# A change to a kernel

A Trainium2 kernel in raw Bass. Each change is traced through the code before it is run; then its result is given, and at the end why.

## The inputs

From the reference program:

~~~python
D_MODEL = 1024
BATCH = 1
SEQ = 2048
DEPTH = 1
D_MIX = D_MODEL
HEAD_DIM = 64
D_A = D_MIX // 4
D_B = D_MIX // 4
D_C = D_MIX // 4
D_D = D_MIX - D_A - D_B - D_C
H_B = D_B // HEAD_DIM
H_C = D_C // HEAD_DIM
CONF_KERNEL = 31
LRU_CONV = 4
LRU_C = 8.0
SHORT_CONV = 3
LORA_W = 32
LORA_A = 32
LORA_G = 64
C_COLS = 3 * D_C + LORA_W + LORA_A + LORA_G
P_IN = 2 * D_A + 2 * D_B + C_COLS + 3 * D_D
RWKV_GN_EPS = 64e-5
N_EXPERTS = 64
TOP_K = 8
N_GROUPS = 8
TOPK_GROUPS = 4
E_PER_GROUP = N_EXPERTS // N_GROUPS
D_EXPERT = 256
D_SHARED = 256
ROUTED_SCALE = 2.5
MOE_BLOCK = 128
ALPHA = (2.0 * DEPTH) ** 0.25
BETA = (8.0 * DEPTH) ** -0.25
LN_EPS = 1e-5
kernel_name = "hybrid_conv_lru_rwkv7_shortconv_moe_deepnorm"
~~~

The reference program's inputs, by name, type and shape:

~~~text
x: float32 [1, 2048, 1024]
c: float32 [1, 1024]
w_mod: float32 [1, 1024, 6144]
b_mod: float32 [1, 6144]
w_in: float32 [1, 1024, 2688]
w_out: float32 [1, 1024, 1024]
conv_a: float32 [1, 31, 256]
conv_a_bias: float32 [1, 256]
ln_a_g: float32 [1, 256]
ln_a_b: float32 [1, 256]
conv_b: float32 [1, 4, 256]
conv_b_bias: float32 [1, 256]
w_rg: float32 [1, 4, 64, 64]
b_rg: float32 [1, 256]
w_ig: float32 [1, 4, 64, 64]
b_ig: float32 [1, 256]
lru_lambda: float32 [1, 256]
mu_c: float32 [1, 896]
w0: float32 [1, 256]
w_w2: float32 [1, 32, 256]
a0: float32 [1, 256]
w_a2: float32 [1, 32, 256]
w_g2: float32 [1, 64, 256]
k_k: float32 [1, 256]
k_a: float32 [1, 256]
r_k: float32 [1, 4, 64]
gn_g: float32 [1, 256]
gn_b: float32 [1, 256]
conv_d: float32 [1, 3, 256]
ln1_g: float32 [1, 1024]
ln1_b: float32 [1, 1024]
w_router: float32 [1, 1024, 64]
e_bias: float32 [1, 64]
w13: float32 [1, 64, 1024, 512]
w2: float32 [1, 64, 256, 1024]
ws13: float32 [1, 1024, 512]
ws2: float32 [1, 256, 1024]
ln2_g: float32 [1, 1024]
ln2_b: float32 [1, 1024]
~~~

## The kernel

This version passes the check below. Parts that the changes do not touch are left out, as marked.

~~~python
from contextlib import ExitStack
import concourse.bass as bass
from concourse import mybir
P = 128
D = 1024
DC = D // P
SEQ = 2048
TB = 512
NTB = SEQ // TB
NCH = TB // P
NPROJ = 2688
NPT = NPROJ // P
GRP = 3
NGRP = NPT // GRP
HALO_A, HALO_B, HALO_D = 30, 3, 2
NE = 64
TOPK = 8
NGR = 8
DE = 256
NBLK = 192
CAP = SEQ
LEVELS = [1, 2, 4, 8, 16, 32, 64]
ALPHA = 2.0 ** 0.25
# ... lines 24 to 30 left out
I32 = mybir.dt.int32
# ... lines 32 to 41 left out
class Count:
    seen = {}
    def __init__(self, sem, part):
        self.sem, self.n, self.part = sem, 0, (part, sem.name)
    def mark(self, key, by=1):
        self.n += by
        Count.seen[self.part, key] = self.n
        return by
    def at(self, key):
# ... lines 51 to 54 left out
def build(nc, t):
# ... lines 56 to 58 left out
    U2 = dram("u2_rows", (SEQ + P, D))
    X1 = dram("x1_rows", (SEQ, D))
# ... lines 61 to 67 stand in the diff
    lists_written = top.enter_context(nc.semaphore("lists_written"))
    def stage(tag):
        return [Count(h, tag) for h in handles]
    def need(eng, c, key):
        eng.wait_ge(c.sem, c.at(key))
    def stepper(eng, c):
        def do(ins, key=None, wait=True):
            ins.then_inc(c.sem, c.mark(key if key is not None else ("step", c.n)))
            if wait:
                eng.wait_ge(c.sem, c.n)
        return do
    def sb(stack, name, shape, dt=F32):
        return stack.enter_context(nc.sbuf_tensor(name, shape, dt))
    bank = [top.enter_context(nc.psum_tensor(f"bank{i}", [P, 512], F32)) for i in range(8)]
    ident = sb(top, "ident", [P, P])
    ones = sb(top, "ones", [P, P])
# ... lines 84 to 87 left out
    mix = ExitStack()
    def mb(name, shape, dt=F32):
        return sb(mix, name, shape, dt)
# ... lines 91 to 105 left out
    g1p1 = mb("g1p1", [P, D])
    sc2p1 = mb("sc2p1", [P, D])
    sh2r = mb("sh2r", [P, D])
    ln1g = mb("ln1g", [P, D])
    ln1b = mb("ln1b", [P, D])
# ... lines 111 to 115 left out
    pd = mb("pd", [P, 2, HALO_D + TB])
    yd = mb("yd", [P, 2, TB])
# ... lines 118 to 126 stand in the diff
    small = mb("small", [P, 64])
    rt = mb("rt", [P, 512])
    tw = mb("tw", [P, TOPK, 2], I32)
# ... lines 130 to 133 left out
    taken = [0]
    def cut(*dims):
        n = 1
        for d in dims:
            n *= d
        a = arena[:, taken[0]:taken[0] + n]
        taken[0] += n
        assert taken[0] <= ARENA, taken
        if len(dims) == 2:
            return a.rearrange("p (a b) -> p a b", a=dims[0])
        if len(dims) == 3:
            return a.rearrange("p (a b c) -> p a b c", a=dims[0], b=dims[1])
        return a
    def cvc(name, i=0):
        o, w = CV[name]
        assert i < w
# ... lines 150 to 156 stand in the diff
    crep = cut(DC, P)
    rows = [flat(kh), flat(bh), g1p1[:, :], sh2r[:, :], sc2p1[:, :], g2p1[:, :]]
    brow = [flat(x) for x in (*tmp[0:5], yd)]
    listpat = kr[0:NE + 1, :, :, :, :].rearrange("p a b c d -> p (a b c d)").bitcast(I32)
    with nc.Block() as block:
        @block.gpsimd
        def _(pool):
# ... lines 164 to 169 left out
            do(pool.affine_select(out=ident[:, :], in_=ident[:, :], compare_op=ALU.not_equal, fill=1.0, base=0,
                                  pattern=[[-1, P]], channel_multiplier=1))
            for j in range(4):
                m = maskf[:, j * P:(j + 1) * P]
                do(pool.affine_select(out=m, in_=m, compare_op=ALU.is_ge if j % 2 else ALU.is_gt, fill=0.0, base=0,
                                      pattern=[[1, P]], channel_multiplier=-1))
            for j, m in enumerate(LEVELS):
                nb = P // (2 * m)
                v = levm[:, j, :].rearrange("p (n h m) -> p n h m", h=2, m=m)[:, :, 1, :]
                do(pool.memset(v, 1.0))
                do(pool.affine_select(out=v, in_=v, compare_op=ALU.is_ge, fill=0.0, base=0,
                                      pattern=[[-2 * m, nb], [0, m]], channel_multiplier=1))
                do(pool.affine_select(out=v, in_=v, compare_op=ALU.is_ge, fill=0.0, base=m - 1,
                                      pattern=[[2 * m, nb], [0, m]], channel_multiplier=-1))
            for h in range(2):
                do(pool.memset(blk1[64 * h:64 * h + 64, 64 * h:64 * h + 64], 1.0))
                e = eye2[64 * h:64 * h + 64, :]
                do(pool.affine_select(out=e, in_=e, compare_op=ALU.not_equal, fill=1.0, base=0,
                                      pattern=[[-1, 64]], channel_multiplier=1))
            do(pool.memset(scan_keep[:, :].rearrange("p (c n) -> p c n", n=P)[:, :, 0:1], 0.0))
            do(pool.iota(iota_e[:, :, :], pattern=[[0, TOPK], [1, NE]], base=0, channel_multiplier=0,
                         allow_small_or_imprecise_dtypes=True))
# ... lines 192 to 216 left out
            def load(dst, src):
                act.dma_start(dst, src).then_inc(PL.sem, PL.mark("all", 16))
# ... lines 219 to 259 left out
        def _(dve):
# ... lines 261 to 268 left out
                        do(dve.tensor_scalar(rows[r], rows[r], 1.0, None, ALU.add), ("row", r))
# ... lines 270 to 283 left out
            do(dve.tensor_tensor(acc, acc, z, ALU.mult))
            do(dve.tensor_scalar(z, cv[:, o:o + 2], -1.0, 0.0, ALU.mult, ALU.max))
# ... lines 286 to 292 stand in the diff
    taken[0] = 0
    gm = cut(8, 4 * P)
    em = cut(8, P)
    xi = cut(8, P)
    xt = cut(8, P)
    pm = cut(8, P)
    rb = cut(8, P)
# ... lines 300 to 312 stand in the diff
    mask_u = maskf[:, :].bitcast(U32)
    TAIL = list(range(7, NPT))
    EVEN = lambda n: WE if n % 2 == 0 else WO
    with nc.Fori(0, NTB) as it:
      with nc.Block() as block:
        @block.sync
        def _(sp):
            sp.dma_start(ut, t["xt"][:, :, bass.ds(it * TB, TB)]).then_inc(XL.sem, 16)
# ... lines 321 to 327 left out
            sp.dma_start(ws13, t["ws13"].rearrange("(p c) n -> p c n", c=DC)).then_inc(SL.sem, 16)
            sp.dma_start(ws2, t["ws2"].rearrange("(p c) n -> p c n", c=2)).then_inc(SL.sem, 16)
            def load_rows(tt):
                c = (R0, R1)[tt % 2]
                sp.dma_start(xr[tt % 2], t["x"][bass.ds(it * TB + tt * P, P), :]).then_inc(c.sem, c.mark(tt, 16))
            for tt in range(2):
# ... lines 334 to 340 stand in the diff
                sp.dma_start(U2[bass.ds(it * TB + tt * P, P), :], u2).then_inc(ST.sem, ST.mark(("u2", tt), 16))
                need(sp, AC, ("ysh", tt))
# ... lines 343 to 348 stand in the diff
            def mark(mm, key):
                mm.then_inc(PE.sem, PE.mark(key))
# ... lines 351 to 496 left out
                mark(pe.matmul(bank[1 + ct][:, :], blk1[:, :], tmp[2][:, ct, :], start=True, stop=True), ("gnv", ct))
            need(pe, AC, "lasq")
# ... lines 499 to 517 stand in the diff
                    mm = pe.transpose(bank[2 + k // 4][:, (k % 4) * P:(k % 4 + 1) * P], v[:, :, k], ident[:, :])
                    if k % 4 == 3:
# ... lines 520 to 526 left out
                if tt == 0:
                    pe.wait_ge(SL.sem, 32)
# ... lines 529 to 535 left out
                for k in range(2):
                    mm = pe.transpose(bank[6][:, k * P:(k + 1) * P], v[:, :, k], ident[:, :])
                mark(mm, ("hst", tt))
# ... lines 539 to 545 stand in the diff
        def _(act):
            do = stepper(act, AC)
            def evac(n):
                need(act, PE, ("proj", n))
                src = bank[n % 4][:, :]
                if n < 7:
                    do(act.activation(pc[:, n, 1:1 + TB], src, ACT.Copy), ("evac", n), wait=False)
                elif n in (7, 9):
                    do(act.activation(ya[:, (n - 7) // 2, :], src, ACT.Sigmoid), ("evac", n), wait=False)
                elif n in (11, 12):
                    do(act.activation(xb[:, n - 11, HALO_B:], src, ACT.Copy), ("evac", n), wait=False)
                elif n in (13, 14):
                    do(act.activation(yb[:, n - 13, :], src, ACT.Gelu_apprx_tanh), ("evac", n), wait=False)
                elif n in (15, 16):
                    do(act.activation(yd[:, n - 15, :], src, ACT.Copy), ("evac", n), wait=False)
                elif n in (17, 18):
                    do(act.activation(pd[:, n - 17, HALO_D:], src, ACT.Copy), ("evac", n), wait=False)
# ... lines 563 to 608 left out
            for w in range(2):
# ... lines 610 to 623 left out
                for cc in range(2):
                    need(act, PE, ("wg", w, cc))
                    do(act.activation(pm[:, 4 * cc:4 * cc + 4, :].rearrange("p a b -> p (a b)"), bank[1 + cc][:, :], ACT.Copy,
                                      scale=-1.0), ("wg", w, cc), wait=False)
# ... lines 628 to 644 left out
            for ct in range(2):
                need(act, DV, ("laz", ct))
                do(act.activation(ya[:, ct, :], ya[:, ct, :], ACT.Silu, bias=cvc("ln_a_b", ct), scale=cvc("ln_a_g", ct)), "ya", wait=False)
            for tt in range(NCH):
                need(act, DV, ("var", tt))
                do(act.activation(small[:, 44:45], small[:, 41:42], ACT.Sqrt, bias=epsc[:, 0:1]), ("std", tt), wait=False)
                for k in range(2):
                    need(act, PE, ("u2t", tt, k))
                    do(act.activation(u2t[:, 4 * k:4 * k + 4, :].rearrange("p a b -> p (a b)"), bank[2 + k][:, :], ACT.Copy),
                       ("u2t", tt), wait=False)
# ... lines 655 to 659 left out
                do(act.activation(hs, bank[5][:, 0:256], ACT.Silu), ("silu", tt), wait=False)
                need(act, PE, ("hst", tt))
                do(act.activation(hst, bank[6][:, 0:256], ACT.Copy), ("hst", tt), wait=False)
                need(act, PE, ("ysh", tt))
# ... lines 664 to 670 stand in the diff
            v = lambda a: flat(a).rearrange("p (a b) -> p a b", b=P)
            krv = lambda j: kr[:, :, :, j, :].rearrange("p a b c -> p (a b) c")
            dve.wait_ge(XL.sem, 16)
            for c in range(DC):
                do(dve.tensor_scalar(ut[:, c, :], ut[:, c, :], sccol[:, c:c + 1], shcol[:, c:c + 1], ALU.mult, ALU.add), ("ut", c), wait=False)
            for j in (6, 0, 2, 4):
# ... lines 677 to 682 left out
                do(dve.tensor_copy(pclast[:, j:j + m], pc[:, j:j + m, TB]), wait=False)
# ... lines 684 to 840 left out
                do(dve.tensor_tensor(g, g, x, ALU.mult), "yc")
            need(dve, AC, "las")
# ... lines 843 to 871 stand in the diff
                gs, top, rep, keep = rt[:, 256:268], rt[:, 268:276], rt[:, 276:288], rt[:, 288:296]
                msk, slots, best, w8 = rt[:, 296:360], rt[:, 360:424], rt[:, 424:432], rt[:, 432:440]
# ... lines 874 to 912 left out
        def _(pool):
# ... lines 914 to 927 left out
            do(pool.tensor_copy(hid[:, :, 0:HALO_A], hid[:, :, TB:TB + HALO_A]), wait=False)
            do(pool.tensor_copy(xb[:, :, 0:HALO_B], xb[:, :, TB:TB + HALO_B]), wait=False)
            do(pool.tensor_copy(pd[:, :, 0:HALO_D], pd[:, :, TB:TB + HALO_D]), wait=False)
# ... lines 931 to 937 left out
            pool.wait_ge(lists_written, it * (16 * TOPK * NCH) + 16 * TOPK * NCH)
# ... lines 939 to 948 stand in the diff
    lists = sb(moe, "lists", [P, LST, 2], I32)
# ... lines 950 to 961 stand in the diff
        def _(pe):
            def mark(mm, key):
                mm.then_inc(PE.sem, PE.mark(key))
            mark(pe.matmul(bank[0][0:NE, 0:1], cum_sel[:, :], ones[:, 0:1], start=True, stop=True), "count")
            need(pe, DV, "has")
            mark(pe.matmul(bank[1][0:NE, 0:1], maskf[0:NE, P:P + NE], nb[:, 0:1], start=True, stop=True), "end")
            mark(pe.matmul(bank[2][0:NE, 0:1], maskf[0:NE, 0:NE], nb[:, 2:3], start=True, stop=True), "turn")
# ... lines 969 to 983 stand in the diff
        def _(dve):
# ... lines 985 to 993 left out
            do(dve.tensor_scalar(cmp[:, :], iob[:, :], nb[:, 1:2], None, ALU.is_ge), "cmp")
# ... lines 995 to 998 left out
            do(dve.tensor_copy(urow[:, 0:1], bank[5][0:1, 0:1]))
# ... lines 1000 to 1011 stand in the diff
            do(dve.tensor_copy(tab[:, :, PAR], r[3][:, :]))
            do(dve.tensor_scalar(tab[:, :, NEED], r[2][:, :], 1.0, None, ALU.add))
# ... lines 1014 to 1025 left out
    raw13 = sb(moe, "raw13", [P, 2, DC * 512])
    raw2 = sb(moe, "raw2", [P, 2, 2 * D])
    w13p = [sb(moe, f"w13_{n}", [P, 2 * DC, 512], F32R) for n in ("high", "low")]
    w2p = [sb(moe, f"w2_{n}", [P, 2 * 2, D], F32R) for n in ("high", "low")]
    xg = [sb(moe, f"xg{i}", [P, D]) for i in range(2)]
    xt_p = [[sb(moe, f"xt{i}_{n}", [P, DC, P], F32R) for n in ("high", "low")] for i in range(2)]
    hm = [sb(moe, f"hm{i}", [P, DE]) for i in range(2)]
    ht_p = [[sb(moe, f"ht{i}_{n}", [P, DE], F32R) for n in ("high", "low")] for i in range(2)]
    yo = [sb(moe, f"yo{i}", [P, D]) for i in range(2)]
# ... lines 1035 to 1037 left out
    PARTS = ((0, 0), (0, 1), (1, 0))
    def sem(name):
        return top.enter_context(nc.semaphore(name))
# ... lines 1041 to 1048 stand in the diff
    x_turned = sem("x_turned")
    xt_high = sem("xt_high")
    xt_low = sem("xt_low")
    h_ready = sem("h_ready")
    gate_ready = sem("gate_ready")
    hm_ready = sem("hm_ready")
    h_turned = sem("h_turned")
    ht_high = sem("ht_high")
    ht_low = sem("ht_low")
    y_ready = sem("y_ready")
    yo_d = sem("yo_d")
    yo_a = sem("yo_a")
# ... lines 1061 to 1066 stand in the diff
        def _(sp):
# ... lines 1068 to 1079 stand in the diff
                             LISTS[bass.ds(row, P), :]).then_inc(lists_loaded[1], 16)
# ... lines 1081 to 1089 stand in the diff
                sp.wait_ge(w2_loaded[q], pairs * 16)
            sp.sem_inc(loads_done, 1)
            sp.wait_ge(loads_done, 1)
            sp.drain()
# ... lines 1094 to 1161 stand in the diff
            n = act.value_load(used[0:1, 0:1], min_val=1, max_val=NBLK)
            with act.Fori(0, NBLK // 2) as i:
# ... lines 1164 to 1281 stand in the diff
            n = pool.value_load(used[0:1, 0:1], min_val=1, max_val=NBLK)
            pool.memset(zero[:, :], 0).then_inc(idx_ready, 1)
            pool.wait_ge(idx_ready, 1)
            for c in lists_loaded:
                pool.wait_ge(c, 8 * NBLK)
            pool.sem_clear(idx_ready)
            def places(dst, b):
                pool.tensor_copy(dst[:, 1:2], lists[:, bass.ds(b, 1), 0]).then_inc(idx_ready, 1)
                pool.wait_ge(idx_ready, 1)
            def gather(q):
                pool.tensor_tensor(gidx[q][:, 0:1], gidx[q][:, 1:2], zero[:, :], ALU.add).then_inc(idx_ready, 1)
                pool.wait_ge(idx_ready, 2)
                pool.indirect_dma_start(out=xg[q][:, :], out_offset=None, in_=U2[:, :],
                                        in_offset=bass.IndirectOffsetOnAxis(ap=gidx[q][:, 0:1], axis=0)).then_inc(x_gathered[q], 16)
# ... lines 1296 to 1352 left out
            def load(b, q):
                sp.dma_start(xa[:, q, :], X1[tile_rows(b), :]).then_inc(rows_in[q], 16)
                sp.dma_start(yy[:, q, :], YACC[tile_rows(b), :]).then_inc(rows_in[q], 16)
# ... lines 1356 to 1393 left out
                    def do(ins, wait=True):
                        ins.then_inc(own, 1)
                        n[0] += 1
                        if wait:
                            dve.wait_ge(own, n[0])
# ... lines 1399 to 1441 left out
~~~

## The check

Each version is built for the chip and then run in the instruction-level simulator with its race detector on. The run must end, and the outputs must be finite and agree with the reference within bounds. A version can fail by a data race, a semaphore race, a deadlock, NaN or inf, wrong values, a read of memory that it has not written, or a refusal by the build. The simulator fills memory that was never written with NaN and refuses most reads of bytes that still belong to an earlier tile.

## Change 1, to the kernel above

~~~diff
--- before.py
+++ after.py
@@ -61,7 +61,8 @@
     YACC = dram("y_acc", (SEQ + P, D))
     LISTS = dram("expert_lists", ((NE + 1) * CAP, 2), I32)
     names = ["pe_steps", "act_steps", "dve_steps", "pool_steps", "x_loaded", "w_even_loaded", "w_odd_loaded",
-             "params_loaded", "rows0_loaded", "rows1_loaded", "shared_w_loaded", "rows_stored", "shared_stored"]
+             "params_loaded", "rows0_loaded", "rows1_loaded", "shared_w_loaded", "u2_stored", "shared_stored",
+             "x1_even_stored", "x1_odd_stored"]
     handles = [top.enter_context(nc.semaphore(n)) for n in names]
     span = range(min(h.num for h in handles), max(h.num for h in handles) + 1)
     assert len(span) == len(handles)
@@ -118,9 +119,10 @@
     pc = mb("pc", [P, 7, 1 + TB])
     pclast = mb("pclast", [P, 7])
     tmp = [mb(f"tmp{i}", [P, 2, TB]) for i in range(7)]
-    kr = mb("kr", [P, 2, NCH, 2, P])
-    bh = mb("bh", [P, 2, TB])
-    kh = mb("kh", [P, 2, TB])
+    factors = mb("factors", [P, 8 * TB])
+    kr = factors[:, 0:4 * TB].rearrange("p (t c j n) -> p t c j n", t=2, c=NCH, j=2)
+    bh = factors[:, 4 * TB:6 * TB].rearrange("p (t n) -> p t n", t=2)
+    kh = factors[:, 6 * TB:8 * TB].rearrange("p (t n) -> p t n", t=2)
     state = mb("state", [P, 2, 64])
     s_in = mb("s_in", [P, 2, 64])
     dsc = mb("dsc", [P, 2, NCH, 2])
@@ -150,7 +152,7 @@
         return cv[:, o + i:o + i + 1]
     def flat(a):
         return a[:, :, :].rearrange("p a b -> p (a b)")
-    PE, AC, DV, PO, XL, WE, WO, PL, R0, R1, SL, ST, SS = stage("setup")
+    PE, AC, DV, PO, XL, WE, WO, PL, R0, R1, SL, ST, SS, X0, X1S = stage("setup")
     MC = 6 * D // 512
     taken[0] = 0
     wm = [cut(DC, 512) for _ in range(2)]
@@ -286,7 +288,7 @@
             do(dve.scalar_tensor_tensor(out=acc, in0=acc, scalar=2.0, in1=z, op0=ALU.mult, op1=ALU.add))
             do(dve.tensor_scalar(chalf[:, :], acc, 4.0, None, ALU.mult))
     nc.all_engine_barrier(sems_to_clear=span)
-    PE, AC, DV, PO, XL, WE, WO, PL, R0, R1, SL, ST, SS = stage("mix")
+    PE, AC, DV, PO, XL, WE, WO, PL, R0, R1, SL, ST, SS, X0, X1S = stage("mix")
     taken[0] = 0
     ut = cut(DC, TB)
     wb = [cut(DC, GRP * P) for _ in range(2)]
@@ -300,13 +302,13 @@
     tk = cut(2, 3, 256)
     rk = cut(4, P)
     phi = cut(4, 64)
-    taken[0] = 0
-    ws13 = cut(DC, 512)
+    ws13 = factors[:, :].rearrange("p (c n) -> p c n", c=DC)
+    taken[0] = DC * TB + DC * GRP * P
     ws2 = cut(2, D)
     xr = [cut(D) for _ in range(2)]
-    x1 = cut(D)
-    u2 = cut(D)
-    u2t = cut(DC, P)
+    x1 = [flat(tmp[0]), flat(tmp[1])]
+    u2 = flat(tmp[5])
+    u2t = flat(tmp[6]).rearrange("p (c n) -> p c n", c=DC)
     ysh = flat(tmp[2])
     hs = tmp[3][:, 0, 0:256]
     hst = tmp[3][:, 1, 0:256]
@@ -334,7 +336,7 @@
                 load_rows(tt)
             for tt in range(NCH):
                 need(sp, DV, ("x1", tt))
-                sp.dma_start(X1[bass.ds(it * TB + tt * P, P), :], x1).then_inc(ST.sem, ST.mark(("x1", tt), 16))
+                sp.dma_start(X1[bass.ds(it * TB + tt * P, P), :], x1[tt % 2]).then_inc((X0, X1S)[tt % 2].sem, (X0, X1S)[tt % 2].mark(tt, 16))
                 if tt + 2 < NCH:
                     load_rows(tt + 2)
                 need(sp, DV, ("u2", tt))
@@ -343,6 +345,8 @@
                 sp.dma_start(YACC[bass.ds(it * TB + tt * P, P), :], ysh).then_inc(SS.sem, SS.mark(tt, 16))
             sp.wait_ge(ST.sem, ST.n)
             sp.wait_ge(SS.sem, SS.n)
+            sp.wait_ge(X0.sem, X0.n)
+            sp.wait_ge(X1S.sem, X1S.n)
             sp.drain()
         @block.tensor
         def _(pe):
@@ -499,19 +503,25 @@
             for ct in range(2):
                 mm = pe.matmul(bank[3][:, :], ones[:, :], tmp[3][:, ct, :], start=(ct == 0), stop=(ct == 1))
             mark(mm, "lav")
-            for tt in range(NCH):
+            def project_out(tt):
                 ts = slice(tt * P, (tt + 1) * P)
                 if tt == 0:
                     need(pe, DV, "yc")
                     need(pe, AC, "ya")
                 else:
-                    need(pe, AC, ("ysh", tt - 1))
+                    need(pe, DV, ("outev", tt - 1))
                 mats = [ya[:, 0, ts], ya[:, 1, ts], yb[:, 0, ts], yb[:, 1, ts],
                         pc[:, 0, 1 + tt * P:1 + (tt + 1) * P], pc[:, 1, 1 + tt * P:1 + (tt + 1) * P], yd[:, 0, ts], yd[:, 1, ts]]
                 for n in range(2):
                     for k in range(DC):
                         mm = pe.matmul(bank[n][:, :], mats[k], wout[:, k, n * 512:(n + 1) * 512], start=(k == 0), stop=(k == DC - 1))
                     mark(mm, ("out", tt, n))
+            project_out(0)
+            for tt in range(NCH):
+                if tt + 1 < NCH:
+                    project_out(tt + 1)
+                if tt:
+                    need(pe, AC, ("ysh", tt - 1))
                 need(pe, DV, ("u2", tt))
                 v = u2.rearrange("p (n c) -> p n c", c=DC)
                 for k in range(DC):
@@ -539,7 +549,7 @@
                 need(pe, AC, ("hst", tt))
                 for n in range(2):
                     for k in range(2):
-                        mm = pe.matmul(bank[n][:, :], hst[:, k * P:(k + 1) * P], ws2[:, k, n * 512:(n + 1) * 512],
+                        mm = pe.matmul(bank[2 + n][:, :], hst[:, k * P:(k + 1) * P], ws2[:, k, n * 512:(n + 1) * 512],
                                        start=(k == 0), stop=(k == 1))
                 mark(mm, ("ysh", tt))
         @block.scalar
@@ -664,7 +674,7 @@
                 if tt:
                     need(act, SS, tt - 1)
                 for n in range(2):
-                    do(act.activation(ysh[:, n * 512:(n + 1) * 512], bank[n][:, :], ACT.Copy), ("ysh", tt), wait=False)
+                    do(act.activation(ysh[:, n * 512:(n + 1) * 512], bank[2 + n][:, :], ACT.Copy), ("ysh", tt), wait=False)
         @block.vector
         def _(dve):
             do = stepper(dve, DV)
@@ -843,29 +853,35 @@
             do(dve.reciprocal(tmp[4][:, 0, :], tmp[4][:, 0, :]))
             for ct in range(2):
                 do(dve.tensor_tensor(ya[:, ct, :], ya[:, ct, :], tmp[4][:, 0, :], ALU.mult), ("laz", ct), wait=False)
-            for tt in range(NCH):
-                st = small[:, 46:58]
-                mv = small[:, 40:42]
+            def residual(tt):
+                x = x1[tt % 2]
                 need(dve, R0 if tt % 2 == 0 else R1, tt)
-                if tt:
-                    need(dve, ST, ("u2", tt - 1))
+                if tt >= 2:
+                    need(dve, (X0, X1S)[tt % 2], tt - 2)
                 for n in range(2):
                     need(dve, PE, ("out", tt, n))
                     ns = slice(n * 512, (n + 1) * 512)
-                    do(dve.tensor_tensor(x1[:, ns], bank[n][:, :], g1p1[:, ns], ALU.mult), ("outev", tt), wait=(n == 1))
-                do(dve.scalar_tensor_tensor(out=x1, in0=xr[tt % 2], scalar=ALPHA, in1=x1, op0=ALU.mult, op1=ALU.add), ("res", tt))
+                    do(dve.tensor_tensor(x[:, ns], bank[n][:, :], g1p1[:, ns], ALU.mult), ("outev", tt), wait=(n == 1))
+                do(dve.scalar_tensor_tensor(out=x, in0=xr[tt % 2], scalar=ALPHA, in1=x, op0=ALU.mult, op1=ALU.add), ("res", tt))
+            residual(0)
+            for tt in range(NCH):
+                x = x1[tt % 2]
+                st = small[:, 46:58]
+                mv = small[:, 40:42]
                 for n in range(2):
-                    do(dve.bn_stats(st[:, 6 * n:6 * n + 6], x1[:, n * 512:(n + 1) * 512]), wait=(n == 1))
+                    do(dve.bn_stats(st[:, 6 * n:6 * n + 6], x[:, n * 512:(n + 1) * 512]), wait=(n == 1))
                 do(dve.bn_aggr(mv, st), ("var", tt))
                 need(dve, AC, ("std", tt))
                 do(dve.reciprocal(small[:, 44:45], small[:, 44:45]))
-                do(dve.tensor_scalar(x1, x1, mv[:, 0:1], small[:, 44:45], ALU.subtract, ALU.mult))
-                do(dve.tensor_tensor(x1, x1, ln1g[:, :], ALU.mult))
-                do(dve.tensor_tensor(x1, x1, ln1b[:, :], ALU.add), ("x1", tt))
+                do(dve.tensor_scalar(x, x, mv[:, 0:1], small[:, 44:45], ALU.subtract, ALU.mult))
+                do(dve.tensor_tensor(x, x, ln1g[:, :], ALU.mult))
+                do(dve.tensor_tensor(x, x, ln1b[:, :], ALU.add), ("x1", tt))
                 if tt:
                     need(dve, ST, ("u2", tt - 1))
-                do(dve.tensor_tensor(u2, x1, sc2p1[:, :], ALU.mult))
+                do(dve.tensor_tensor(u2, x, sc2p1[:, :], ALU.mult))
                 do(dve.tensor_tensor(u2, u2, sh2r[:, :], ALU.add), ("u2", tt))
+                if tt + 1 < NCH:
+                    residual(tt + 1)
                 need(dve, AC, ("score", tt))
                 sc, bi = rt[:, 0:64], rt[:, 64:128]
                 sel, g8 = rt[:, 128:192], rt[:, 192:256]
@@ -939,10 +955,11 @@
             do(pool.tensor_tensor(pclast[:, 0:1], epsc[:, 0:1], epsc[:, 1:2], ALU.add))
       nc.all_engine_barrier(sems_to_clear=span)
     mix.close()
-    PE, AC, DV, PO, XL, WE, WO, PL, R0, R1, SL, ST, SS = stage("tables")
+    PE, AC, DV, PO, XL, WE, WO, PL, R0, R1, SL, ST, SS, X0, X1S = stage("tables")
     moe = ExitStack()
     ROW, PAR, NEED, SPLIT, EVEN_W, ODD_W, PAR1 = range(7)
-    tab = sb(moe, "tab", [1, NBLK, 8], I32)
+    NTAB = NBLK + 2
+    tab = sb(moe, "tab", [1, NTAB, 8], I32)
     turn_e = sb(moe, "turn_e", [1, NE], I32)
     used = sb(moe, "used", [1, 4], I32)
     LST = NBLK + 4
@@ -950,12 +967,12 @@
     small_t = ExitStack()
     nb = sb(small_t, "nb", [NE, 8])
     nbi = sb(small_t, "nbi", [NE, 2], I32)
-    iob = sb(small_t, "iob", [NE, NBLK])
+    iob = sb(small_t, "iob", [NE, NTAB])
     ioe = sb(small_t, "ioe", [NE, 1])
-    cmp = sb(small_t, "cmp", [NE, NBLK])
+    cmp = sb(small_t, "cmp", [NE, NTAB])
     hot = sb(small_t, "hot", [NE, NE])
-    r = [sb(small_t, f"row{i}", [1, NBLK]) for i in range(6)]
-    ri = [sb(small_t, f"rowi{i}", [1, NBLK], I32) for i in range(2)]
+    r = [sb(small_t, f"row{i}", [1, NTAB]) for i in range(6)]
+    ri = [sb(small_t, f"rowi{i}", [1, NTAB], I32) for i in range(2)]
     urow = sb(small_t, "urow", [1, 2])
     with nc.Block() as block:
         @block.tensor
@@ -969,15 +986,15 @@
             mark(pe.matmul(bank[5][0:1, 0:1], nb[:, 0:1], ones[0:NE, 0:1], start=True, stop=True), "blocks")
             mark(pe.matmul(bank[5][0:1, 8:9], nb[:, 2:3], ones[0:NE, 0:1], start=True, stop=True), "turns")
             need(pe, DV, "cmp")
-            mark(pe.matmul(bank[3][0:1, 0:NBLK], ones[0:NE, 0:1], cmp[:, :], start=True, stop=True), "e")
-            mark(pe.matmul(bank[4][0:1, 0:NBLK], nb[:, 0:1], cmp[:, :], start=True, stop=True), "s")
-            mark(pe.matmul(bank[6][0:1, 0:NBLK], nb[:, 2:3], cmp[:, :], start=True, stop=True), "o")
+            mark(pe.matmul(bank[3][0:1, 0:NTAB], ones[0:NE, 0:1], cmp[:, :], start=True, stop=True), "e")
+            mark(pe.matmul(bank[4][0:1, 0:NTAB], nb[:, 0:1], cmp[:, :], start=True, stop=True), "s")
+            mark(pe.matmul(bank[6][0:1, 0:NTAB], nb[:, 2:3], cmp[:, :], start=True, stop=True), "o")
             need(pe, DV, "hot")
             mark(pe.matmul(bank[7][0:1, 0:NE], ioe[:, :], hot[:, :], start=True, stop=True), "turn_e")
         @block.gpsimd
         def _(pool):
             do = stepper(pool, PO)
-            do(pool.iota(iob[:, :], pattern=[[1, NBLK]], base=0, channel_multiplier=0, allow_small_or_imprecise_dtypes=True))
+            do(pool.iota(iob[:, :], pattern=[[1, NTAB]], base=0, channel_multiplier=0, allow_small_or_imprecise_dtypes=True))
             do(pool.iota(ioe[:, :], pattern=[[1, 1]], base=0, channel_multiplier=1, allow_small_or_imprecise_dtypes=True), "iota")
             do(pool.memset(lists[:, NBLK:LST, :], 0))
         @block.vector
@@ -1000,12 +1017,12 @@
             do(dve.tensor_copy(urow[:, 1:2], bank[5][0:1, 8:9]))
             do(dve.tensor_copy(used[:, 0:2], urow[:, :]))
             need(dve, PE, "o")
-            do(dve.tensor_tensor(r[0][:, :], iob[0:1, :], bank[4][0:1, 0:NBLK], ALU.subtract))
-            do(dve.tensor_scalar(r[1][:, :], bank[3][0:1, 0:NBLK], float(CAP // P), None, ALU.mult))
+            do(dve.tensor_tensor(r[0][:, :], iob[0:1, :], bank[4][0:1, 0:NTAB], ALU.subtract))
+            do(dve.tensor_scalar(r[1][:, :], bank[3][0:1, 0:NTAB], float(CAP // P), None, ALU.mult))
             do(dve.tensor_tensor(r[1][:, :], r[0][:, :], r[1][:, :], ALU.add))
             do(dve.tensor_scalar(tab[:, :, ROW], r[1][:, :], float(P), float(NE * CAP), ALU.mult, ALU.min))
             do(dve.tensor_scalar(urow[:, 1:2], urow[:, 1:2], -1.0, None, ALU.add))
-            do(dve.tensor_scalar(r[2][:, :], bank[6][0:1, 0:NBLK], urow[:, 1:2], None, ALU.min))
+            do(dve.tensor_scalar(r[2][:, :], bank[6][0:1, 0:NTAB], urow[:, 1:2], None, ALU.min))
             do(dve.tensor_copy(ri[0][:, :], r[2][:, :]))
             do(dve.tensor_scalar(ri[1][:, :], ri[0][:, :], 1, None, ALU.bitwise_and))
             do(dve.tensor_copy(r[3][:, :], ri[1][:, :]))
@@ -1041,8 +1058,10 @@
     w13_loaded = [sem("w13_even_loaded"), sem("w13_odd_loaded")]
     w2_loaded = [sem("w2_even_loaded"), sem("w2_odd_loaded")]
     loads_done = sem("loads_done")
-    w_high = sem("w_high")
-    w_low = sem("w_low")
+    w13_high = sem("w13_high")
+    w13_low = sem("w13_low")
+    w2_high = sem("w2_high")
+    w2_low = sem("w2_low")
     lists_loaded = [sem("lists_even_loaded"), sem("lists_odd_loaded")]
     idx_ready = sem("idx_ready")
     x_gathered = [sem("x0_gathered"), sem("x1_gathered")]
@@ -1061,6 +1080,7 @@
     y_added = [sem("y0_added"), sem("y1_added")]
     yo_free = sem("yo_free")
     NPAIR = NBLK // 2
+    PIECES = 4
     HB = (4, 7)
     with nc.Block() as block:
         @block.sync
@@ -1068,12 +1088,14 @@
             w13v = t["w13"].rearrange("e (p c) n -> e p (c n)", c=DC)
             w2v = t["w2"].rearrange("e (p c) n -> e p (c n)", c=2)
             turns = sp.value_load(used[0:1, 1:2], min_val=1, max_val=NE)
-            def load(o, q):
+            def load13(o, q):
                 e = sp.value_load(turn_e[0:1, bass.ds(o, 1)], min_val=0, max_val=NE - 1)
                 sp.dma_start(raw13[:, q, :], w13v[bass.ds(e, 1)].rearrange("e p n -> p (e n)")).then_inc(w13_loaded[q], 16)
+                return e
+            def load2(e, q):
                 sp.dma_start(raw2[:, q, :], w2v[bass.ds(e, 1)].rearrange("e p n -> p (e n)")).then_inc(w2_loaded[q], 16)
             for q in range(2):
-                load(q, q)
+                load2(load13(q, q), q)
             with sp.Fori(0, NBLK // 2) as i:
                 row = sp.value_load(tab[0:1, bass.ds(i * 2 + 1, 1), ROW], min_val=0, max_val=(NE + 1) * CAP - P)
                 sp.dma_start(lists[:, bass.ds(i * 2 + 1, 1), :].rearrange("p a c -> p (a c)"),
@@ -1081,9 +1103,10 @@
             with sp.Fori(1, NE // 2) as i:
                 with sp.If(turns > i * 2):
                     for q in range(2):
-                        sp.wait_ge(w_high, i * 2 + q - 1)
-                        sp.wait_ge(w_low, i * 2 + q - 1)
-                        load(i * 2 + q, q)
+                        sp.wait_ge(w13_low, i * 2 + q - 1)
+                        e = load13(i * 2 + q, q)
+                        sp.wait_ge(w2_low, i * 2 + q - 1)
+                        load2(e, q)
             pairs = sp.snap((turns + 1) // 2)
             for q in range(2):
                 sp.wait_ge(w13_loaded[q], pairs * 16)
@@ -1094,68 +1117,65 @@
         @block.tensor
         def _(pe):
             pe.sem_inc(y_ready, 1)
+            pe.sem_inc(h_ready, 1)
             n = pe.value_load(used[0:1, 0:1], min_val=1, max_val=NBLK)
-            def turn_x(b, q):
+            def turn_x(q):
                 v = xg[q][:, :].rearrange("p (n c) -> p n c", c=DC)
                 for k in range(DC):
                     mm = pe.transpose(bank[k // 4][:, (k % 4) * P:(k % 4 + 1) * P], v[:, :, k], ident[:, :])
                     if k % 4 == 3:
                         mm.then_inc(x_turned, 1)
-            for q in range(2):
-                pe.wait_ge(x_gathered[q], 16)
-                if q:
+            def turn_h(b, q):
+                pe.wait_ge(hm_ready, b + 1)
+                v = hm[q][:, :].rearrange("p (n c) -> p n c", c=2)
+                for k in range(2):
+                    mm = pe.transpose(bank[HB[q]][:, k * P:(k + 1) * P], v[:, :, k], ident[:, :])
+                mm.then_inc(h_turned, 1)
+            def up(b, q):
+                par = pe.value_load(tab[0:1, bass.ds(b, 1), PAR], min_val=0, max_val=1)
+                turn = pe.value_load(tab[0:1, bass.ds(b, 1), NEED], min_val=1, max_val=NE)
+                pe.wait_ge(w13_low, turn)
+                pe.wait_ge(xt_low, b * 2 + 2)
+                for k in range(DC):
+                    for m, (xp, wp) in enumerate(PARTS):
+                        mm = pe.matmul(bank[2 + q][:, :], xt_p[q][xp][:, k, :],
+                                       w13p[wp][:, bass.ds(par * DC + k, 1), :].rearrange("p a n -> p (a n)"),
+                                       start=(k == 0 and m == 0), stop=(k == DC - 1 and m == 2))
+                mm.then_inc(h_ready, 1)
+            def down(b, q):
+                par = pe.value_load(tab[0:1, bass.ds(b, 1), PAR], min_val=0, max_val=1)
+                turn = pe.value_load(tab[0:1, bass.ds(b, 1), NEED], min_val=1, max_val=NE)
+                pe.wait_ge(w2_low, turn)
+                pe.wait_ge(ht_low, b + 1)
+                pe.wait_ge(yo_d, b + 1)
+                pe.wait_ge(yo_a, b + 1)
+                for h in range(2):
+                    for k in range(2):
+                        for m, (xp, wp) in enumerate(PARTS):
+                            mm = pe.matmul(bank[5 + h][:, :], ht_p[q][xp][:, k * P:(k + 1) * P],
+                                           w2p[wp][:, bass.ds(par * 2 + k, 1), h * 512:(h + 1) * 512].rearrange("p a n -> p (a n)"),
+                                           start=(k == 0 and m == 0), stop=(k == 1 and m == 2))
+                mm.then_inc(y_ready, 1)
+            for b in range(2):
+                pe.wait_ge(x_gathered[b], 16)
+                if b:
                     pe.wait_ge(xt_low, 2)
-                turn_x(q, q)
+                turn_x(b)
+            up(0, 0)
+            pe.wait_ge(x_gathered[0], 32)
+            pe.wait_ge(xt_low, 4)
+            turn_x(0)
+            turn_h(0, 0)
             with pe.Fori(0, NPAIR) as i:
                 with pe.If(n > i * 2):
-                    def up(q):
-                        b = i * 2 + q
-                        par = pe.value_load(tab[0:1, bass.ds(b, 1), PAR], min_val=0, max_val=1)
-                        turn = pe.value_load(tab[0:1, bass.ds(b, 1), NEED], min_val=1, max_val=NE)
-                        pe.wait_ge(w_low, turn)
-                        pe.wait_ge(w_high, turn)
-                        pe.wait_ge(xt_low, b * 2 + 2)
-                        pe.wait_ge(xt_high, b * 2 + 2)
-                        for k in range(DC):
-                            for m, (xp, wp) in enumerate(PARTS):
-                                mm = pe.matmul(bank[2 + q][:, :], xt_p[q][xp][:, k, :],
-                                               w13p[wp][:, bass.ds(par * DC + k, 1), :].rearrange("p a n -> p (a n)"),
-                                               start=(k == 0 and m == 0), stop=(k == DC - 1 and m == 2))
-                        mm.then_inc(h_ready, 1)
-                        return par
-                    def turn_h(q):
-                        pe.wait_ge(hm_ready, i * 2 + q + 1)
-                        v = hm[q][:, :].rearrange("p (n c) -> p n c", c=2)
-                        for k in range(2):
-                            mm = pe.transpose(bank[HB[q]][:, k * P:(k + 1) * P], v[:, :, k], ident[:, :])
-                        mm.then_inc(h_turned, 1)
-                    def next_x(q):
-                        b = i * 2 + q + 2
-                        pe.wait_ge(x_gathered[q], i * 16 + 32)
-                        pe.wait_ge(xt_low, b * 2)
-                        pe.wait_ge(xt_high, b * 2)
-                        turn_x(b, q)
-                    def down(q, par):
-                        b = i * 2 + q
-                        pe.wait_ge(ht_low, b + 1)
-                        pe.wait_ge(ht_high, b + 1)
-                        pe.wait_ge(yo_d, b + 1)
-                        pe.wait_ge(yo_a, b + 1)
-                        for h in range(2):
-                            for k in range(2):
-                                for m, (xp, wp) in enumerate(PARTS):
-                                    mm = pe.matmul(bank[5 + h][:, :], ht_p[q][xp][:, k * P:(k + 1) * P],
-                                                   w2p[wp][:, bass.ds(par * 2 + k, 1), h * 512:(h + 1) * 512].rearrange("p a n -> p (a n)"),
-                                                   start=(k == 0 and m == 0), stop=(k == 1 and m == 2))
-                        mm.then_inc(y_ready, 1)
-                    p0 = up(0)
-                    p1 = up(1)
-                    turn_h(0)
-                    next_x(0)
-                    down(0, p0)
-                    turn_h(1)
-                    next_x(1)
-                    down(1, p1)
+                    for s in range(2):
+                        b, q = i * 2 + s + 1, 1 - s
+                        up(b, q)
+                        pe.wait_ge(x_gathered[q], i * 16 + 32 + 16 * s)
+                        pe.wait_ge(xt_low, b * 2 + 4)
+                        turn_x(q)
+                        down(b - 1, s)
+                        turn_h(b, q)
         @block.scalar
         def _(act):
             act.sem_inc(yo_a, 1)
@@ -1164,118 +1184,118 @@
                 row = act.value_load(tab[0:1, bass.ds(i * 2, 1), ROW], min_val=0, max_val=(NE + 1) * CAP - P)
                 act.dma_start(lists[:, bass.ds(i * 2, 1), :].rearrange("p a c -> p (a c)"),
                               LISTS[bass.ds(row, P), :]).then_inc(lists_loaded[0], 16)
-            def split(par):
-                act.activation(w13p[0][:, bass.ds(par * DC, DC), :].rearrange("p a n -> p (a n)"),
-                               raw13[:, bass.ds(par, 1), :].rearrange("p a n -> p (a n)"), ACT.Copy)
+            def split13(par):
+                w = DC // PIECES
+                for k in range(PIECES):
+                    act.activation(w13p[0][:, bass.ds(par * DC + k * w, w), :].rearrange("p a n -> p (a n)"),
+                                   raw13[:, bass.ds(par, 1), k * w * 512:(k + 1) * w * 512].rearrange("p a n -> p (a n)"),
+                                   ACT.Copy).then_inc(w13_high, 1)
+            def split2(par):
                 act.activation(w2p[0][:, bass.ds(par * 2, 2), :].rearrange("p a n -> p (a n)"),
-                               raw2[:, bass.ds(par, 1), :].rearrange("p a n -> p (a n)"), ACT.Copy).then_inc(w_high, 1)
+                               raw2[:, bass.ds(par, 1), :].rearrange("p a n -> p (a n)"), ACT.Copy).then_inc(w2_high, 1)
             def copy_x(b, q):
                 for h in range(2):
                     act.wait_ge(x_turned, b * 2 + 1 + h)
                     act.activation(xt_p[q][0][:, 4 * h:4 * h + 4, :].rearrange("p a b -> p (a b)"), bank[h][:, :],
                                    ACT.Copy).then_inc(xt_high, 1)
-            def maybe_split(b):
+            def next_turn(b, loaded, done, split):
                 flag = act.value_load(tab[0:1, bass.ds(b, 1), SPLIT], min_val=0, max_val=1)
                 with act.If(flag > 0):
                     even = act.value_load(tab[0:1, bass.ds(b, 1), EVEN_W], min_val=16, max_val=16 * NE)
                     odd = act.value_load(tab[0:1, bass.ds(b, 1), ODD_W], min_val=16, max_val=16 * NE)
                     par = act.value_load(tab[0:1, bass.ds(b, 1), PAR1], min_val=0, max_val=1)
-                    for c in (w13_loaded, w2_loaded):
-                        act.wait_ge(c[0], even)
-                        act.wait_ge(c[1], odd)
-                    act.wait_ge(y_ready, b + 1)
+                    act.wait_ge(loaded[0], even)
+                    act.wait_ge(loaded[1], odd)
+                    act.wait_ge(done, b + 1)
                     split(par)
+            def gate(b, q):
+                act.wait_ge(h_ready, b + 2)
+                act.activation(hm[q][:, :], bank[2 + q][:, 0:DE], ACT.Silu).then_inc(gate_ready, 1)
             act.wait_ge(w13_loaded[0], 16)
+            split13(0)
             act.wait_ge(w2_loaded[0], 16)
-            split(0)
-            for q in range(2):
-                copy_x(q, q)
+            split2(0)
+            for b in range(2):
+                copy_x(b, b)
             for c in lists_loaded:
                 act.wait_ge(c, 8 * NBLK)
+            act.wait_ge(w13_loaded[1], 16)
+            act.wait_ge(h_ready, 1)
+            next_turn(0, w13_loaded, h_ready, split13)
+            gate(0, 0)
+            copy_x(2, 0)
             with act.Fori(0, NPAIR) as i:
                 with act.If(n > i * 2):
-                    def gate(q):
-                        b = i * 2 + q
-                        act.wait_ge(h_ready, b + 1)
-                        act.activation(hm[q][:, :], bank[2 + q][:, 0:DE], ACT.Silu).then_inc(gate_ready, 1)
-                    def copy_h(q):
-                        b = i * 2 + q
-                        act.wait_ge(h_turned, b + 1)
-                        act.activation(ht_p[q][0][:, :], bank[HB[q]][:, 0:DE], ACT.Copy).then_inc(ht_high, 1)
-                    def out(q):
-                        b = i * 2 + q
-                        act.wait_ge(y_ready, b + 2)
-                        act.wait_ge(yo_free, b + 1)
-                        act.activation(yo[q][:, 512:1024], bank[6][:, :], ACT.Copy,
-                                       scale=lists[:, bass.ds(b, 1), 1].bitcast(F32)).then_inc(yo_a, 1)
-                    maybe_split(i * 2)
-                    gate(0)
-                    gate(1)
-                    copy_h(0)
-                    copy_x(i * 2 + 2, 0)
-                    out(0)
-                    copy_h(1)
-                    copy_x(i * 2 + 3, 1)
-                    maybe_split(i * 2 + 1)
-                    out(1)
+                    for s in range(2):
+                        b, q = i * 2 + s + 1, 1 - s
+                        act.wait_ge(h_turned, b)
+                        act.activation(ht_p[s][0][:, :], bank[HB[s]][:, 0:DE], ACT.Copy).then_inc(ht_high, 1)
+                        next_turn(b - 1, w2_loaded, y_ready, split2)
+                        next_turn(b, w13_loaded, h_ready, split13)
+                        gate(b, q)
+                        copy_x(b + 2, q)
+                        act.wait_ge(y_ready, b + 1)
+                        act.wait_ge(yo_free, b)
+                        act.activation(yo[s][:, 512:1024], bank[6][:, :], ACT.Copy,
+                                       scale=lists[:, bass.ds(b - 1, 1), 1].bitcast(F32)).then_inc(yo_a, 1)
         @block.vector
         def _(dve):
             dve.sem_inc(yo_d, 1)
             n = dve.value_load(used[0:1, 0:1], min_val=1, max_val=NBLK)
-            def split(par):
-                dve.tensor_tensor(w13p[1][:, bass.ds(par * DC, DC), :].rearrange("p a n -> p (a n)"),
-                                  raw13[:, bass.ds(par, 1), :].rearrange("p a n -> p (a n)"),
-                                  w13p[0][:, bass.ds(par * DC, DC), :].rearrange("p a n -> p (a n)").bitcast(F32), ALU.subtract)
+            def split13(par, turn):
+                w = DC // PIECES
+                for k in range(PIECES):
+                    dve.wait_ge(w13_high, turn * PIECES + k + 1)
+                    at = bass.ds(par * DC + k * w, w)
+                    mm = dve.tensor_tensor(w13p[1][:, at, :].rearrange("p a n -> p (a n)"),
+                                           raw13[:, bass.ds(par, 1), k * w * 512:(k + 1) * w * 512].rearrange("p a n -> p (a n)"),
+                                           w13p[0][:, at, :].rearrange("p a n -> p (a n)").bitcast(F32), ALU.subtract)
+                mm.then_inc(w13_low, 1)
+            def split2(par, turn):
+                dve.wait_ge(w2_high, turn + 1)
                 dve.tensor_tensor(w2p[1][:, bass.ds(par * 2, 2), :].rearrange("p a n -> p (a n)"),
                                   raw2[:, bass.ds(par, 1), :].rearrange("p a n -> p (a n)"),
                                   w2p[0][:, bass.ds(par * 2, 2), :].rearrange("p a n -> p (a n)").bitcast(F32),
-                                  ALU.subtract).then_inc(w_low, 1)
+                                  ALU.subtract).then_inc(w2_low, 1)
             def copy_x(b, q):
                 for h in range(2):
                     dve.wait_ge(xt_high, b * 2 + 1 + h)
                     dve.tensor_tensor(xt_p[q][1][:, 4 * h:4 * h + 4, :].rearrange("p a b -> p (a b)"), bank[h][:, :],
                                       xt_p[q][0][:, 4 * h:4 * h + 4, :].rearrange("p a b -> p (a b)").bitcast(F32),
                                       ALU.subtract).then_inc(xt_low, 1)
-            def maybe_split(b):
+            def next_turn(b, split):
                 flag = dve.value_load(tab[0:1, bass.ds(b, 1), SPLIT], min_val=0, max_val=1)
                 with dve.If(flag > 0):
                     turn = dve.value_load(tab[0:1, bass.ds(b, 1), NEED], min_val=1, max_val=NE)
                     par = dve.value_load(tab[0:1, bass.ds(b, 1), PAR1], min_val=0, max_val=1)
-                    dve.wait_ge(w_high, turn + 1)
-                    split(par)
-            dve.wait_ge(w_high, 1)
-            split(0)
-            for q in range(2):
-                copy_x(q, q)
+                    split(par, turn)
+            def times_up(b, q):
+                dve.wait_ge(gate_ready, b + 1)
+                dve.tensor_tensor(hm[q][:, :], hm[q][:, :], bank[2 + q][:, DE:2 * DE], ALU.mult).then_inc(hm_ready, 1)
+            split13(0, 0)
+            split2(0, 0)
+            for b in range(2):
+                copy_x(b, b)
             for c in lists_loaded:
                 dve.wait_ge(c, 8 * NBLK)
+            next_turn(0, split13)
+            times_up(0, 0)
+            copy_x(2, 0)
             with dve.Fori(0, NPAIR) as i:
                 with dve.If(n > i * 2):
-                    def times_up(q):
-                        b = i * 2 + q
-                        dve.wait_ge(gate_ready, b + 1)
-                        dve.tensor_tensor(hm[q][:, :], hm[q][:, :], bank[2 + q][:, DE:2 * DE], ALU.mult).then_inc(hm_ready, 1)
-                    def copy_h(q):
-                        b = i * 2 + q
-                        dve.wait_ge(ht_high, b + 1)
-                        dve.tensor_tensor(ht_p[q][1][:, :], bank[HB[q]][:, 0:DE], ht_p[q][0][:, :].bitcast(F32),
+                    for s in range(2):
+                        b, q = i * 2 + s + 1, 1 - s
+                        dve.wait_ge(ht_high, b)
+                        dve.tensor_tensor(ht_p[s][1][:, :], bank[HB[s]][:, 0:DE], ht_p[s][0][:, :].bitcast(F32),
                                           ALU.subtract).then_inc(ht_low, 1)
-                    def out(q):
-                        b = i * 2 + q
-                        dve.wait_ge(y_ready, b + 2)
-                        dve.wait_ge(yo_free, b + 1)
-                        dve.tensor_scalar(yo[q][:, 0:512], bank[5][:, :], lists[:, bass.ds(b, 1), 1].bitcast(F32), None,
+                        next_turn(b - 1, split2)
+                        next_turn(b, split13)
+                        times_up(b, q)
+                        copy_x(b + 2, q)
+                        dve.wait_ge(y_ready, b + 1)
+                        dve.wait_ge(yo_free, b)
+                        dve.tensor_scalar(yo[s][:, 0:512], bank[5][:, :], lists[:, bass.ds(b - 1, 1), 1].bitcast(F32), None,
                                           ALU.mult).then_inc(yo_d, 1)
-                    maybe_split(i * 2)
-                    times_up(0)
-                    times_up(1)
-                    copy_h(0)
-                    copy_x(i * 2 + 2, 0)
-                    out(0)
-                    copy_h(1)
-                    copy_x(i * 2 + 3, 1)
-                    maybe_split(i * 2 + 1)
-                    out(1)
         @block.gpsimd
         def _(pool):
             pool.sem_inc(yo_free, 2)
~~~

### Trace

1. Hunks in order.
- Semaphores: `rows_stored` becomes `u2_stored`; `x1_even_stored` and `x1_odd_stored` are added, inside `span`.
- `kr`, `bh` and `kh` become views of one `factors` [P, 4096] buffer.
- `ws13` moves onto `factors`; `ws2` and `xr` move to arena offset 7168. `x1` becomes two buffers (tmp0, tmp1), `u2` is tmp5, `u2t` is tmp6.
- SP uses X0/X1S for x1 stores and waits on them at the end.
- PE runs `project_out(tt+1)` ahead; shared-expert output moves from banks 0/1 to 2/3.
- DVE splits out `residual` and runs it one tile ahead.
- Tables grow to `NTAB` = 194.
- Expert stage: `w_high`/`w_low` split into four semaphores, w13 is converted in four pieces, and up/down/turn are re-pipelined by one block on PE, ACT and DVE. Pool is not altered.

2. Do the `factors` views keep shape and extent? kr needs 2·4·2·128 = 2048 = 4·TB elements; bh and kh need 1024 each; the total is 4096. `ws13` as (8, 512) is also 4096. The merges in `listpat`, `krv` and `flat` are of dense dims: in `krv`, stride a = 1024 equals 4 times stride b = 256. The views are legal.

3. Does the arena fit? The scan cuts are gm 4096, five of 1024 (9216), tk 1536 (10752), rk 512 (11264), phi 256: 11520, already asserted. The new cuts start at 7168: ws2 ends at 9216 and xr at 11264. It fits.

4. Can the ws13 load overwrite kr/bh/kh while the scan reads them, or xr overwrite tk/rk? The load follows lines 321 to 327, which are left out. The old wait had to release arena bytes 0 to 8192, which include gm, em, xi, xt and pm, themselves scan buffers. Whether it also covers the last read of kh, bh, tk and rk cannot be read here. This remains an open risk, not a finding.

5. Are tmp0, tmp1, tmp5 and tmp6 free when x1, u2 and u2t are written? `residual(0)` writes after `need(dve, PE, ("out", tt, n))`. PE reaches that after `need(pe, DV, "yc")` and `need(pe, AC, "ya")`, behind its own lav matmul. So PE and ACT reads are behind that wait, and so are the printed DVE uses, the last of them marked `"yc"`. Writes of u2 and u2t come later still. Hidden Pool uses are not visible.

6. x1 double buffer, four tiles. Tile 0 uses tmp0 and X0 reaches 16; tile 1 uses tmp1 and X1S reaches 16. `residual(2)` waits X0 ≥ 16 by `need(dve, (X0, X1S)[tt % 2], tt - 2)`; tile 3 waits X1S ≥ 16. Each semaphore has one DMA outstanding, which avoids the shared-count hazard the Trainium skill describes on its DMA page. The new end waits of SP close both at 32 before the clearing barrier.

7. xr reload: `load_rows(tt + 2)` follows `need(sp, DV, ("x1", tt))`, after `residual(tt)` read the slot. `residual(1)` waits R1 ≥ 16 and `residual(2)` waits R0 ≥ 32. u2 is rewritten only after `need(dve, ST, ("u2", tt - 1))`; PE's transposes of it ended before AC score(tt-1), which DVE waited for.

8. PSUM in the tail. `project_out(1)` writes banks 0/1 after outev(0), whose last mark is the n = 1 evacuation. Banks 2/3 carry transposes, then ysh. Transposes of tile tt come after `need(pe, AC, ("ysh", tt - 1))`; ysh matmuls come after AC hst(tt), which is behind the u2t copies on ACT. No two engines meet in a bank. Cycle check: PE out(1) needs outev(0); DVE goes u2(0), residual(1), then score(0); PE does out(1) before the score work. Nothing is circular, and the last trip has no `project_out(4)`.

9. Why 194 table columns? The loop reaches b = 2·95+1+1 = 192, read by `up` and `next_turn`. `tab`, `iob`, `cmp`, `r` and `ri` all grow; 194 fp32 fit a 2 KiB bank. NEED is clipped by `urow` − 1, so a spare block asks for at most the last turn. Lines 1014 to 1025, which fill SPLIT, are left out.

10. Weight protocol. For turn T, DVE waits `w13_high` ≥ 4T+k+1 and increments `w13_low` once on its last piece: T+1. ACT may overwrite the high slot after `h_ready` ≥ b+1; h_ready starts at 1, so this means up(b−1) ended. `split2` at b−1 waits `y_ready` ≥ b: down(b−2) ended. SP reloads raw slots after `w13_low` and `w2_low` ≥ T−1, when split T−2 ended. Conversion for a turn is made during the previous turn's first block, before PE needs it.

11. Loop by hand, i = 0. s = 0: b = 1, q = 1; up(1) into bank 3 waits xt_low ≥ 4; turn_x(1) for block 3 waits gathered[1] ≥ 32 and xt_low ≥ 6 (block 2, copied in the prologue); down(0) waits ht_low ≥ 1 and yo ≥ 1; turn_h(1). ACT: copy_h(0), gate(1) at h_ready ≥ 3, copy_x(3), out(0) at y_ready ≥ 2. The orders match. s = 1: b = 2, q = 0, gathered[0] ≥ 48, the third even block, correct. A middle trip i = 5, s = 0: b = 11, block 13 is the seventh odd, 5·16+32 = 112, correct.

12. Slot reuse. xt_p[q] is rewritten by copy_x(b+2) after gate(b), hence after up(b). Bank 2+q is rewritten by up(b) after xt_low 2b+2, behind times_up(b−2) on DVE. hm[q] is rewritten after h_ready b+2, behind turn_h(b−2) on PE. ht_p[s] at b−1 follows y_ready ≥ b, so down(b−3) ended. Banks 5/6 are guarded by yo_d and yo_a ≥ b. Dropped xt_high, ht_high and w_high waits are implied, since DVE waits on each before its low increment.

13. Last trip, M pairs: PE waits for the gather of block 2M+2, where the old loop ended at 2M+1. Does Pool issue it? The Pool loop lies in lines 1296 to 1352, left out. `LST = NBLK + 4` lists allow blocks up to NBLK+3, which suits a Pool that gathers b+4 in trip b. If it gathered only b+2, PE would hang at the end. The extent of `lists` favours the longer run-ahead, but does not prove it.

14. Forecast: no printed line yields a fault. The riskiest new access is the ws13 DMA onto `factors`, resting on an unseen wait; next is the extra gather at the last trip, for which the `LST` margin speaks. The riskiest printed access, the early rewrite of x1, is closed by `need(dve, (X0, X1S)[tt % 2], tt - 2)`. A pass is expected, with a hang or a race as the remaining risks.

Verdict before the run: it passes the check (chance of passing: 73 in 100).

### Result

The version passed the check.

## Why change 1 passed

A near version failed with a semaphore race:

~~~text
SemaphoreRace: DVE (I-2609) waits for semaphore $111 rows_stored >= 32, which can be met by SP (I-558) (incremented it to 16), SP (I-567) (incremented it to 32) and also by SP (I-567) (incremented it to 32), SP (I-571) (incremented it to 48): on hardware the wait may pass after either.
~~~

From that version to this one:

~~~diff
--- before.py
+++ after.py
@@ -62,5 +62,6 @@
     LISTS = dram("expert_lists", ((NE + 1) * CAP, 2), I32)
     names = ["pe_steps", "act_steps", "dve_steps", "pool_steps", "x_loaded", "w_even_loaded", "w_odd_loaded",
-             "params_loaded", "rows0_loaded", "rows1_loaded", "shared_w_loaded", "rows_stored", "shared_stored"]
+             "params_loaded", "rows0_loaded", "rows1_loaded", "shared_w_loaded", "u2_stored", "shared_stored",
+             "x1_even_stored", "x1_odd_stored"]
     handles = [top.enter_context(nc.semaphore(n)) for n in names]
     span = range(min(h.num for h in handles), max(h.num for h in handles) + 1)
@@ -152,5 +153,5 @@
     def flat(a):
         return a[:, :, :].rearrange("p a b -> p (a b)")
-    PE, AC, DV, PO, XL, WE, WO, PL, R0, R1, SL, ST, SS = stage("setup")
+    PE, AC, DV, PO, XL, WE, WO, PL, R0, R1, SL, ST, SS, X0, X1S = stage("setup")
     MC = 6 * D // 512
     taken[0] = 0
@@ -288,5 +289,5 @@
             do(dve.tensor_scalar(chalf[:, :], acc, 4.0, None, ALU.mult))
     nc.all_engine_barrier(sems_to_clear=span)
-    PE, AC, DV, PO, XL, WE, WO, PL, R0, R1, SL, ST, SS = stage("mix")
+    PE, AC, DV, PO, XL, WE, WO, PL, R0, R1, SL, ST, SS, X0, X1S = stage("mix")
     taken[0] = 0
     ut = cut(DC, TB)
@@ -336,5 +337,5 @@
             for tt in range(NCH):
                 need(sp, DV, ("x1", tt))
-                sp.dma_start(X1[bass.ds(it * TB + tt * P, P), :], x1[tt % 2]).then_inc(ST.sem, ST.mark(("x1", tt), 16))
+                sp.dma_start(X1[bass.ds(it * TB + tt * P, P), :], x1[tt % 2]).then_inc((X0, X1S)[tt % 2].sem, (X0, X1S)[tt % 2].mark(tt, 16))
                 if tt + 2 < NCH:
                     load_rows(tt + 2)
@@ -345,4 +346,6 @@
             sp.wait_ge(ST.sem, ST.n)
             sp.wait_ge(SS.sem, SS.n)
+            sp.wait_ge(X0.sem, X0.n)
+            sp.wait_ge(X1S.sem, X1S.n)
             sp.drain()
         @block.tensor
@@ -855,5 +858,5 @@
                 need(dve, R0 if tt % 2 == 0 else R1, tt)
                 if tt >= 2:
-                    need(dve, ST, ("x1", tt - 2))
+                    need(dve, (X0, X1S)[tt % 2], tt - 2)
                 for n in range(2):
                     need(dve, PE, ("out", tt, n))
@@ -953,5 +956,5 @@
       nc.all_engine_barrier(sems_to_clear=span)
     mix.close()
-    PE, AC, DV, PO, XL, WE, WO, PL, R0, R1, SL, ST, SS = stage("tables")
+    PE, AC, DV, PO, XL, WE, WO, PL, R0, R1, SL, ST, SS, X0, X1S = stage("tables")
     moe = ExitStack()
     ROW, PAR, NEED, SPLIT, EVEN_W, ODD_W, PAR1 = range(7)
~~~

The place most easily broken is the store counting once `residual` runs a tile ahead. In the near version both x1 and u2 stores incremented `rows_stored`: x1(0) to 16, u2(0) to 32, x1(1) to 48.

The wait for 32 is `need(dve, ST, ("u2", tt - 1))` at tt = 1. The moved loop reaches it only after the step keyed `("x1", tt)`, which lets SP issue the x1(1) store. So x1(0), u2(0) and x1(1) could all be in flight, likely I-558, I-567 and I-571 in the message. Increments of the third could then fill the count while u2(0) still reads `u2`, which DVE is about to overwrite. The DMA skill page states this rule: one semaphore per in-flight slot, since engines finish independently. Before the change a wait on u2(tt - 1) stood ahead of the x1 writes, so x1(1) could not yet be issued.

Here `(X0, X1S)[tt % 2].mark(tt, 16)` takes x1 off ST, leaving u2 alone there. The u2(1) store needs `("u2", 1)`, written after the wait for 16. Likewise x1(2) is stored only after `need(dve, (X0, X1S)[tt % 2], tt - 2)`. Each semaphore then has one store outstanding. A chip run of either version: not run.

The trace in hindsight. The forecast was right. Step 6 decided it: one DMA outstanding on X0 and on X1S, both 32 at the end. It did not argue the other half, that ST now carries u2 alone and the u2(1) store follows the wait for u2(0); step 7 only quotes that wait. The near failure lies on that wait. Step 4 says bytes where `cut` counts elements: the old loads covered arena elements 0 to 8192. It also leaves out `rb` (8192 to 9216), which the `ws2` load now covers as well. Steps 4, 9, 10 and 13 leaned on left-out lines: the ws13 load's wait, the SPLIT column, when conversion falls, and how far Pool gathers. The pass shows the simulator met no race or hang at those places with this input, and does not show which hidden lines prevent them.

To carry over. When a loop is pipelined so that a store can be issued before an earlier store's wait, recount which DMAs share that wait's semaphore, and give each in-flight slot its own.
